# A change to a kernel

A Trainium2 kernel in Tile. Each change is traced through the code before it is run; then its result is given, and at the end why.

## The inputs

From the reference program:

~~~python
D_MODEL = 1024
BATCH = 1
SEQ = 512
DEPTH = 1
DEC_BATCH = 8
DEC_SEQ = 8
PAST_LEN = 256
PAGE_SIZE = 128
RWKV_HEADS = 8
RWKV_HEAD = 64
RWKV_W = RWKV_HEADS * RWKV_HEAD
DECAY_RANK = 64
AAA_RANK = 64
GATE_RANK = 160
RWKV_GN_EPS = 64e-5
NSA_HEADS = 8
NSA_KV = 2
HEAD_DIM = 64
HPG = NSA_HEADS // NSA_KV
NSA_W = NSA_HEADS * HEAD_DIM
KV_W = NSA_KV * HEAD_DIM
L_CMP = 32
D_CMP = 16
CMP_HID = 128
L_SEL = 64
N_SEL = 16
WINDOW = 512
Q_BLK = 128
ROT_DIM = HEAD_DIM // 4
ROPE_THETA = 500000.0
D_FF = -(-8 * D_MODEL // (3 * 256)) * 256
NORM_EPS = 1e-6
NEG = -1e30
FORCE = 1e6
RWKV_COLS = 3 * RWKV_W + DECAY_RANK + AAA_RANK + GATE_RANK
NSA_COLS = NSA_W + 6 * KV_W + 3 * NSA_HEADS
IN_COLS = RWKV_COLS + NSA_COLS + 2 * D_MODEL
RWKV_SPLITS = (RWKV_W, RWKV_W + DECAY_RANK, 2 * RWKV_W + DECAY_RANK, 3 * RWKV_W + DECAY_RANK, 3 * RWKV_W + DECAY_RANK + AAA_RANK)
NSA_SPLITS = tuple(NSA_W + i * KV_W for i in range(7))
kernel_name = 'rwkv7_nsa_gated_hybrid_step'
~~~

## The kernel

This version passes the check below. Parts that the changes do not touch are left out, as marked.

~~~python
import math
from contextlib import ExitStack
from itertools import cycle
from collections import deque
import numpy as np
import concourse.bass as bass
import concourse.tile as tile
from concourse import mybir
from concourse._compat import with_exitstack
F32 = mybir.dt.float32
F32R = mybir.dt.float32r
BF16 = mybir.dt.bfloat16
# ... lines 13 to 17 left out
T = 512
DB = 8
DT = 8
TS = DB * DT
NTOK = T + TS
# ... lines 23 to 30 left out
C_Q, C_KC, C_VC, C_KS, C_VS, C_KW, C_VW, C_GN = 1824, 2336, 2464, 2592, 2720, 2848, 2976, 3104
C_GR, C_GA = 3128, 4152
def shape_constants():
    p = np.arange(128)
    f = np.float32
    ident = np.eye(128, dtype=f)
# ... lines 37 to 40 left out
    same = (s[:, None] // 8 == s[None, :] // 8).astype(f)
# ... lines 42 to 56 left out
    scan = np.ones((128, NTOK), f)
    scan[:, 0:T:64] = 0.0
    scan[:, T::DT] = 0.0
# ... lines 60 to 77 left out
    for pr in range(4):
        sel[b[:, pr] * 8 + t, pr, r] = 1.0
    hsel = (np.arange(8)[None, :] == h[:, None]).astype(f)
    bm = (np.arange(8)[None, :] == ((r % 64) // 8)[:, None]).astype(f)
    return {
        "k_mat": mat,
        "k_tab": tab,
        "k_cmp": cmp_p,
        "k_smn": smn,
        "k_smc": smc,
# ... lines 88 to 95 stand in the diff
    MM = nc.tensor.matmul
    TR = nc.tensor.transpose
    V = nc.vector
    A = nc.scalar
    G = nc.gpsimd
    n_names = [0]
    scratch = ctx.enter_context(tc.tile_pool(name="scratch", bufs=1, space=bass.MemoryType.DRAM))
    def nm(s):
        n_names[0] += 1
        return f"{s}_{n_names[0]}"
# ... lines 106 to 109 left out
            self.p = self.cm.__enter__()
        def close(self):
            self.cm.__exit__(None, None, None)
        def t(self, cols, name, tag=None, bufs=1, dt=F32):
            return self.p.tile([128, cols], dt, name=nm(name), tag=tag or name, bufs=bufs)
# ... lines 115 to 121 stand in the diff
    def f(ap):
        return ap.bitcast(F32)
    def dma(out, in_, eng=None):
        (eng or nc.sync).dma_start(out, in_)
    def tt(e, out, a, b, op):
        e.tensor_tensor(out, a, b, op)
    def bc(ap, shape):
        return ap.to_broadcast(shape)
    def half(a):
        return slice(a * HALF, (a + 1) * HALF)
    base = Pool("base")
    ident, vec, dvec, cst = base.t(128, "ident"), base.t(64, "vec"), base.t(16, "dvec"), base.t(4, "cst")
    ones_r = base.t(128, "ones_r", dt=F32R)
    npow = base.t(32, "npow")
    c_eps, c_ln = (cst[:, i:i + 1] for i in range(2))
    def C(cols=NTOK, name="c", dt=F32):
        return base.t(592, name, "c", 3, dt)[:, 0:cols]
    def tiny(name="tiny"):
        return base.t(48, name, "tiny", 8)
    mat = base.t(512, "mat")
    bones = mat[:, 0:128]
    gmask = (mat[:, 128:256], mat[:, 256:384])
    kcmp, khb = base.t(132, "kcmp"), base.t(16, "khb")
    ident_b, causal_b = base.t(128, "ident_b", dt=BF16), base.t(128, "causal_b", dt=BF16)
    gt = base.t(120, "gt")
    held = Pool("held")
    yr = [held.t(NTOK, "yr", "yr", 4) for _ in range(4)]
    slots = Pool("slots")
    def narrow(tag, name, cols=NTOK, dt=F32):
        p = held if tag in ("o4", "o5", "o6", "o7") else slots
        return p.t(NTOK, name, tag, 1, dt)[:, 0:cols]
    def wide(tag, name, cols=2 * NTOK, dt=F32):
        return slots.t(2 * NTOK, name, tag, 1, dt)[:, 0:cols]
    def block(tag, name, dt=F32):
        return slots.t(10 * NTOK, name, tag, 1, dt)
    hx = [(narrow(f"h{2 * k}", "hh", dt=F32R), narrow(f"h{2 * k + 1}", "hl", dt=F32R)) for k in range(8)]
    scanm, tw, g0, g1 = (narrow(n_, n_) for n_ in ("scanm", "tw", "g0", "g1"))
    wdec, wg0, wg1 = (slots.t(512, n_) for n_ in ("wdec", "wg0", "wg1"))
# ... lines 160 to 174 left out
    vrow, vrow2 = base.t(128, "vrow", "vrow"), x_two[:, 2048:2176]
    shrow = [x_two[:, 0:1024], x_two[:, 1024:1920]]
    V.memset(vrow2[0:64], 0.0)
    for t_ in shrow:
        G.memset(t_[0:8], 0.0)
    for b0, ap in ((0, I["g_mix"][0]), (8, I["g_ffn"][0])):
# ... lines 181 to 184 left out
    for b0 in (C_R, C_K, C_V):
# ... lines 186 to 194 left out
        for b0, name in ((V_W0, "rwkv_w0"), (V_A0, "rwkv_a0"), (V_KK, "rwkv_k_k"), (V_KA, "rwkv_k_a"),
                         (V_LNW, "rwkv_ln_w"), (V_LNB, "rwkv_ln_b")):
# ... lines 197 to 252 left out
    def wsplit(fill, n):
        raw = base.t(1024, "wraw", "wraw", 2)
        fill(raw)
        hi, lo = base.t(1024, "whi", "whi", 2, F32R), base.t(1024, "wlo", "wlo", 2, F32R)
        A.copy(hi[:, 0:n], raw[:, 0:n])
        tt(V, lo[:, 0:n], raw[:, 0:n], f(hi[:, 0:n]), ALU.subtract)
        return hi, lo
    def wcols(src, pieces, kt=8):
        def fill(raw):
            r = raw[:, 0:kt * 128].rearrange("p (k c) -> p k c", c=128)
            for (c0, off, n) in pieces:
                dma(r[:, :, off:off + n], src[:, c0:c0 + n].rearrange("(k p) c -> p k c", p=128))
# ... lines 265 to 268 left out
    def mm3(pt, ws, xs, c, first=True, last=True):
# ... lines 270 to 282 left out
    def split_act(src, hi, lo, scale=None, e=None):
# ... lines 284 to 323 left out
        A.activation(g0, x, AF.Tanh, scale=0.5)
# ... lines 325 to 328 left out
        pt, p2 = PS("ps"), PS("ps")
# ... lines 330 to 338 left out
    tiles, have = deque(), {}
# ... lines 340 to 355 left out
        for n_, b0, new in (("k", 7, lambda: narrow("o0", f"k{i}")), ("r", 3, lambda: narrow("o7", f"r{i}")),
                            ("v", 11, lambda: C(name="v"))):
# ... lines 358 to 365 left out
        inv.extend(wide(x, x) for x in ("im", "iw"))
        bks.extend(wide(x, x) for x in ("bk0", "bk1"))
    def rw_state_tiles(i):
        t_ = state[i % 2]
        S = {"i": i, "par": i % 2, "ct": f"c{i % 2}"}
# ... lines 371 to 380 left out
        A.activation(k2, k, AF.Square, scale=vc(V_KK + i))
        th, a = narrow("o3", "th"), narrow("o4", "a")
# ... lines 383 to 391 left out
        A.activation(en, cum, AF.Exp, scale=KAPPA)
        ec, em = cum, th
        A.activation(ec, cum, AF.Exp, scale=-KAPPA)
        A.activation(em, th, AF.Exp, scale=-KAPPA)
        G.tensor_scalar(kk, k, vc(V_KK + i), None, ALU.mult)
        small_mm([(bones, k2)], lambda c, ss: V.tensor_scalar(k2[:, c], ss, 1e-24, None, ALU.max))
        A.activation(k2, k2, AF.Ln, scale=2.0 ** 20)
        A.activation(k2, k2, AF.Exp, bias=c_ln, scale=-0.5)
        tt(V, kk, kk, k2, ALU.mult)
        G.tensor_scalar(k2, a, vc(V_KA + i), dvec[:, 8 + i:9 + i], ALU.mult, ALU.add)
        kh, ba = k, a
# ... lines 403 to 447 left out
    def rw_inverse(S):
# ... lines 449 to 476 left out
        for t_ in (S["b1"][64:128], S["wt"][64:96]):
            tc.add_manual_dep(G.memset(t_, 0.0).ins, S["scaled"].ins.name, ORDER, reason="behind the scalings")
# ... lines 479 to 546 left out
        pt = PS(S["ct"])
# ... lines 548 to 552 left out
    def rw_samples(S, i):
        ag, gb, bt, sv, lam, par, ct = (S[x] for x in ("ag", "gb", "bt", "sv", "lam", "par", "ct"))
        G.memset(sv[0:64, 8], 0.0)
        yb = S["yb"].rearrange("p (j x) -> p j x", x=128)
# ... lines 557 to 572 left out
        for h in range(2):
            MM(qy[64:128, h * 64:h * 64 + 64], lhsT=gb[0:64, 8, h], rhs=sv[0:64, 8, h], start=False, stop=True,
               skip_group_check=True)
# ... lines 576 to 594 left out
    def rw_chain(S, i):
# ... lines 596 to 598 left out
        yb = S["yb"].rearrange("p (j x) -> p j x", x=128)
        cct = slots.t(640, "cct", f"cc{par}")
        ccs = cycle([cct[:, x * 128:x * 128 + 128] for x in range(5)])
        def cc(name):
            return next(ccs)
        def two(ap):
            return ap.rearrange("p (h i) -> p h i", i=64)
        for c in range(8):
# ... lines 607 to 616 left out
            with tc.high_priority():
                for h in range(2):
                    i_ = MM(qy[0:64, 128 + h * 64:192 + h * 64], lhsT=bt[:, c, h], rhs=sv[:, c, h], start=False, stop=True,
                            skip_group_check=True)
# ... lines 621 to 626 left out
                for h in range(2):
                    MM(qy[64:128, h * 64:h * 64 + 64], lhsT=gb[0:64, c, h], rhs=sv[0:64, c, h], start=False, stop=True,
                       skip_group_check=True)
                A.copy(yb[(c % 2) * 64:(c % 2) * 64 + 64, c // 2], qy[64:128, 0:128])
            anchor[0] = i_
            pull(PULL[i])
        rw_samples(S, i)
        pf = PS(ct)
        TR(pf[:, 0:64], fin[0:64], ident[0:64, 0:64])
        fo = cc("fo")
        A.copy(fo[:, 0:64], pf[:, 0:64])
        dma(O["p_rwkv"][0, 0][2 * i:2 * i + 2].rearrange("h i j -> (h i) j"), fo[:, 0:64])
        st = slots.t(32, "gnst", "gnst", 2)
        y3 = yb.rearrange("p j (h i) -> p (j h) i", i=64)
        V.tensor_reduce(st[:, 0:10], y3, AX.X, ALU.add)
        V.tensor_scalar(st[:, 0:10], st[:, 0:10], -1.0 / 64, None, ALU.mult)
        tt(V, y3, y3, bc(st[:, 0:10, None], [128, 10, 64]), ALU.add)
        sq = slots.t(640, "gnsq", "ye")
        A.activation(sq.rearrange("p (j x) -> p j x", x=128), yb, AF.Square)
        V.tensor_reduce(st[:, 10:20], sq.rearrange("p (h i) -> p h i", i=64), AX.X, ALU.add)
        G.tensor_scalar(st[:, 10:20], st[:, 10:20], 1.0 / 64, GN_EPS, ALU.mult, ALU.add)
        tt(G, st[:, 20:30], st[:, 10:20], npow[:, 0:10], ALU.pow)
        tt(V, y3, y3, bc(st[:, 20:30, None], [128, 10, 64]), ALU.mult)
        p2, pt = PS(ct), PS(ct)
        TR(p2[:, 0:64], yb[0:64, 4], ident[0:64, 0:64])
        for j in range(4):
            TR(pt[:, j * 128:j * 128 + 128], yb[:, j], ident)
        y = slots.t(640, f"yT{i}", "ye")[:, 0:NTOK]
        A.activation(y[:, 0:T], pt, AF.Identity, bias=vc(V_LNB + i), scale=vc(V_LNW + i))
        A.activation(y[:, T:NTOK], p2[:, 0:64], AF.Identity, bias=vc(V_LNB + i), scale=vc(V_LNW + i))
        tt(G, y, y, yr[i], ALU.add)
        cols = slice(i * 128, i * 128 + 128)
        small_mm([(wg0[:, cols], g0), (wg1[0:32, cols], g1[0:32])],
# ... lines 660 to 666 stand in the diff
            A.copy(st[0:m], pt[0:m, 0:128])
            for ti in range(t0, t0 + n):
                for (c0, off, w) in RP[ti]:
                    r0 = (ti - t0) * 9
                    dma(O["p_shift"][0, :, c0:c0 + w], st[r0:r0 + 1, off:off + w])
                    dma(O["s_shift"][0, :, c0:c0 + w], st[r0 + 1:r0 + 9, off:off + w])
    N = {}
    SHUF = list(range(8, 16)) + list(range(8)) + list(range(16, 32))
    def rope(raw, out, tmp):
        V.stream_shuffle(tmp, raw, SHUF)
        tt(V, tmp, tmp, N["sin"], ALU.mult)
        tt(G, out, raw, N["cos"], ALU.mult)
        tt(V, out, out, tmp, ALU.add)
    nsp = scratch.tile([10, 128, NTOK], F32, name="nsp", tag="nsp", bufs=1)
    NS = [[(C_KS, 0, 128)], [(C_VS, 0, 128)], [(C_KW, 0, 128)], [(C_VW, 0, 128)], [(C_KC, 0, 128)], [(C_VC, 0, 128)]]
    NS += [[(C_Q + i * 64, 0, 64), (C_Q + (i + 4) * 64, 64, 64)] for i in range(4)]
    def project(j):
        def evac(cs, pt):
            t_ = half_tile("nsp")
            A.mul(t_, pt, 0.125) if j > 5 else A.copy(t_, pt)
            dma(nsp[j][:, cs], t_)
        return proj(NS[j], evac)
    def projected(j, t_):
        dma(t_, nsp[j])
        return t_
    def to_tokens(x, main, last, name, j):
        pt, p2 = PS("ps"), PS("ps")
        for b in range(4):
            TR(pt[:, b * 128:b * 128 + 128], x[:, b * 128:b * 128 + 128], ident)
        TR(p2[0:64, 0:128], x[:, T:NTOK], ident)
        A.copy(main, pt)
        A.copy(last[0:64], p2[0:64, 0:128])
        dma(O[f"p_{name}"][0, 0].rearrange("(b p) k g d -> p b k (g d)", p=128)[:, :, j],
            main.rearrange("p (b c) -> p b c", c=128))
        o = O[f"s_{name}"][0].rearrange("b t k g d -> b t k (g d)")
        if name == "win":
            for b in range(8):
                dma(o[b, 256:264, j], last[b * 8:b * 8 + 8])
        else:
# ... lines 706 to 877 stand in the diff
            for q in range(2):
                mk = kcmp[:, (2 * x + q) * 32:(2 * x + q) * 32 + 32]
                tt(G, s4[:, q], s4[:, q], bc(mk[:, None, :], [128, 8, 32]), ALU.add)
            s3 = scs[x].rearrange("p (h n) -> p h n", n=32)
            V.tensor_reduce(st[:, 0:16], s3, AX.X, ALU.max, negate=True)
            tt(G, s3, s3, bc(st[:, 0:16, None], [128, 16, 32]), ALU.add)
            A.activation(scs[x], scs[x], AF.Exp)
            V.tensor_reduce(st[:, 16:32], s3, AX.X, ALU.add)
            V.reciprocal(st[:, 16:32], st[:, 16:32])
            for q in range(2):
                gvx = gt4[:, 2 * x + q, :, 0].rearrange("p (g i) -> p i g", g=2)
                V.scalar_tensor_tensor(st[:, 32 + 8 * q:40 + 8 * q].rearrange("p (i g) -> p i g", g=2), gvx,
                                       kcmp[:, 128 + 2 * x + q:129 + 2 * x + q],
# ... lines 891 to 907 stand in the diff
        for bi, name in ((1, "slc"), (2, "win")):
# ... lines 909 to 915 stand in the diff
                    nk = (qt + 1) * 128
                    pS = PS("pS", "pS")
                    MM(pS[:, 0:nk], lhsT=qs[:, qt * 128:qt * 128 + 128], rhs=kh[:, 0:nk], start=True, stop=False,
                       skip_group_check=True)
# ... lines 920 to 928 stand in the diff
                                    ALU.mult, ALU.mult)
                    pT = PS("pT", "pT")
                    for kt in range(qt + 1):
                        TR(pT[:, kt * 128:kt * 128 + 128], P[:, kt * 128:kt * 128 + 128], ident)
                    for m in range(hf + 1):
# ... lines 934 to 936 left out
                        src = pT[:, m * 256:m * 256 + n * 128].rearrange("p (k q) -> p k q", k=n)
                        oh = pth[m].rearrange("p (k q) -> p k q", k=2)[:, 0:n, q * 128:q * 128 + 128]
                        ol = ptl[m].rearrange("p (k q) -> p k q", k=2)[:, 0:n, q * 128:q * 128 + 128]
                        split_act(src, oh, ol)
                for kt in range(2 * hf + 2):
                    m, kk = kt // 2, kt % 2
                    q0 = 128 if kt == 2 * hf + 1 else 0
                    c0 = hf * 256 + q0
# ... lines 945 to 960 stand in the diff
        pg = PS("sT")
        for q in range(4):
            MM(pg[:, q * 24:q * 24 + 24], lhsT=sel[0:64, q * 128:q * 128 + 128], rhs=gv[0:64, 4], start=True, stop=True)
        gm = C(96, name="gm")
        gs = base.t(12, "gs")
        for q in range(4):
            tt(V, gm[:, q * 24:q * 24 + 24].rearrange("p (h b) -> p h b", b=3),
               pg[:, q * 24:q * 24 + 24].rearrange("p (h b) -> p h b", b=3), bc(khb[:, 0:8, None], [128, 8, 3]), ALU.mult)
        V.tensor_reduce(gs.rearrange("p (q b) -> p q b", b=3), gm.rearrange("p (q h b) -> p q b h", h=8, b=3), AX.X, ALU.add)
        ya = narrow("o2", "ysa", 512)
# ... lines 971 to 977 stand in the diff
            return P
        smb = {}
        for n_, w in (("k_smc", 512), ("k_smn", 256)):
            sm_ = C(w, name="smask")
# ... lines 982 to 1017 stand in the diff
                    MM(pS[b2 * 64:b2 * 64 + 64, 0:256], lhsT=N["qbr"][:, (2 * q + b2) * 64:(2 * q + b2) * 64 + 64],
                       rhs=kT[:, b2 * 256:b2 * 256 + 256], start=True, stop=True, skip_group_check=True)
                MM(pS[:, 256:320], lhsT=N["qbr"][:, q * 128:q * 128 + 128], rhs=br["kr"][:, T:NTOK], start=True, stop=False,
                   skip_group_check=True)
                MM(pS[:, 256:320], lhsT=ident_b, rhs=smb["k_smn"][:, q * 64:q * 64 + 64], start=False, stop=True,
                   skip_group_check=True)
                P = softmax(pS[:, 0:320], 320, q, bi)
                pT = PS("sT", "pT")
                for j in range(2):
                    TR(pT[:, j * 128:j * 128 + 128], P[:, j * 128:j * 128 + 128], ident)
                TR(pT[0:64, 256:384], P[:, 256:320], ident)
                PT = slots.t(512, "sPT", next(sPT_tags))[:, 0:384]
                A.copy(PT[:, 0:256], pT[:, 0:256])
                A.copy(PT[0:64, 256:384], pT[0:64, 256:384])
                MM(po[:, q * 128:q * 128 + 128], lhsT=br["vtok"][0:64, 4], rhs=PT[0:64, 256:384], start=q == 0, stop=False,
# ... lines 1033 to 1042 stand in the diff
                yv = ya[q].rearrange("p (b g t h) -> p b g t h", b=8, g=2, t=8)[:, :, g, :, i]
                G.tensor_scalar(N["yf"][i][q, T:NTOK].rearrange("p (b t) -> p b t", t=8), yv, 1.0, None, ALU.mult)
    gsp = scratch.tile([16, 128, NTOK], F32, name="gsp", tag="gsp", bufs=1)
    def gate(c):
        def evac(cs, pt):
            t_ = half_tile("gate")
            A.activation(t_, pt, AF.Tanh, scale=0.5)
            dma(gsp[c][:, cs], t_)
        return proj([((C_GR if c < 8 else C_GA) + (c % 8) * 128, 0, 128)], evac)
    def br_weights(src, c2, permuted):
        def fill(raw):
            r = raw.rearrange("p (k c) -> p k c", c=256)
            cols = slice(c2 * 256, c2 * 256 + 256)
            if permuted:
                v = src.rearrange("(g i d) c -> g d i c", g=2, i=4)
                for g in range(2):
                    dma(r[g * 64:g * 64 + 64], v[g][:, :, cols])
            else:
                dma(r, src[:, cols].rearrange("(k p) c -> p k c", p=128))
        hi, lo = wsplit(fill, 1024)
        return [[(hi[:, k * 256 + x * 128:k * 256 + x * 128 + 128], lo[:, k * 256 + x * 128:k * 256 + x * 128 + 128])
                 for k in range(4)] for x in range(2)]
    def merge_all(mp):
        sp = []
        for ys in (yr, N["yf"]):
            sp.append([])
            for y in ys:
                hi, lo = mp.t(NTOK, "yh", "ysp", 16, F32R), mp.t(NTOK, "yl", "ysp", 16, F32R)
                split_act(y, hi, lo)
                sp[-1].append((hi, lo))
        out = []
        for c2 in range(4):
            wr = br_weights(I["w_br_rwkv"][0], c2, False)
            wn = br_weights(I["w_br_nsa"][0], c2, True)
            for x in range(2):
                c = c2 * 2 + x
                ts_ = []
                for k, ws in enumerate((wr[x], wn[x])):
                    t_ = mp.t(NTOK, "gt", "gtile", 4)
# ... lines 1082 to 1089 left out
    def residual(xpool, x2p):
        xt2 = [load_x(xpool.t(1024, "xt", "xt", 5), j) for j in range(5)]
        x2 = []
        for k in range(8):
# ... lines 1094 to 1097 left out
            t_ = x2p.t(NTOK, "x2", "x2", 8)
# ... lines 1099 to 1122 left out
        A.activation(rs, rs, AF.Exp, scale=-0.5)
        return h2, rs
    def ffn(fp, h2, rs, x2):
        act = []
        for j in range(NFF):
# ... lines 1128 to 1132 left out
            up = C(name="up")
# ... lines 1134 to 1141 left out
    def down_finish(fp, act, x2):
# ... lines 1143 to 1145 left out
        for c in range(8):
# ... lines 1147 to 1157 left out
            for (j0, j1) in ((0, 2), (2, 4), (4, 5)):
# ... lines 1159 to 1163 left out
                src = pt[0:n, 0:w * 128].rearrange("p (j c) -> p j c", j=w)
# ... lines 1165 to 1168 left out
        for j in range(5):
# ... lines 1170 to 1175 left out
            else:
                A.mul(o[0:n, j], o[0:n, j], st[0:n, 16:17])
            if j < 4:
                dma(O["y_prompt"][0, j * 128:(j + 1) * 128], o[:, j])
            else:
                dma(O["y_sample"].rearrange("b t d -> (b t) d"), o[0:64, j])
# ... lines 1182 to 1187 left out
    spare = iter([project(j) for j in range(10)] + [gate(c) for c in range(16)])
    def spares(n):
        tiles.extend(g_ for _, g_ in zip(range(n), spare))
    def ops(i):
        S = rw_state_tiles(i)
# ... lines 1193 to 1196 left out
    for i in range(4):
        pair_tiles(i)
        if i == 1:
            spares(FILL[0])
        if i == 2:
            spares(FILL[1])
    spares(26)
    S_of = [ops(0), ops(1)]
    def fold(i):
        with tc.high_priority():
            rw_merge_inverse(S_of[i])
# ... lines 1208 to 1213 stand in the diff
            fold(i + 1)
# ... lines 1215 to 1231 stand in the diff
    xpool = Pool("xt")
    x2 = residual(xpool, x2p)
    mrg = merge_all(mp)
    xpool.close()
    held.close()
# ... lines 1237 to 1248 left out
    base.close()
_OUT = [
# ... lines 1251 to 1253 left out
    ("s_cmp", (1, 8, 8, 2, 2, 64)), ("s_slc", (1, 8, 8, 2, 2, 64)), ("s_win", (1, 8, 264, 2, 2, 64)),
    ("s_rwkv", (1, 8, 8, 64, 64)), ("s_shift", (1, 8, 1824)),
]
def kernel(**inputs):
# ... lines 1258 to 1260 left out
    arrays, ins, outs = {}, {}, {}
    named = {k: np.ascontiguousarray(v) for k, v in inputs.items()}
    named.update(shape_constants())
    for name, a in named.items():
        key = f"in_{name}"
        arrays[key] = a
        ins[name] = nc.dram_tensor(key, a.shape, mybir.dt.from_np(a.dtype), kind="ExternalInput").ap()
    for name, shape in _OUT:
        outs[name] = nc.dram_tensor(f"out_{name}", shape, F32, kind="ExternalOutput").ap()
# ... lines 1270 to 1274 left out
~~~

## The check

Each version is built for the chip and then run in the instruction-level simulator with its race detector on. The run must end, and the outputs must be finite and agree with the reference within bounds. A version can fail by a data race, a semaphore race, a deadlock, NaN or inf, wrong values, a read of memory that it has not written, or a refusal by the build. The simulator fills memory that was never written with NaN and refuses most reads of bytes that still belong to an earlier tile. Tile gives a tile its slot at its first write; tiles of one tag take their slots in the order in which the code first writes them, while other ready work may be reordered; a deadlock over slots is found when the kernel is built.

## Change 1, to the kernel above

~~~diff
--- before.py
+++ after.py
@@ -88,8 +88,9 @@
         "k_sel": sel.reshape(64, 512),
         "k_hb": np.concatenate([hsel, bm], 1).astype(f),
     }
-FILL = (10, 0, 8, 1)
-PULL = (3, 3, 3, 3)
+FILL = (8, 0, 8, 8)
+PULL = (4, 4, 4, 4)
+TURNS = "hshsaAsbBShs3ssshshsshsshshss"
 @with_exitstack
 def tile_hybrid_step(ctx: ExitStack, tc: tile.TileContext, I: dict, O: dict):
     nc = tc.nc
@@ -115,7 +116,7 @@
     psum = Pool("psum", space=bass.MemoryType.PSUM)
     banks = {t_: cycle(b) for t_, b in {
         "pd": (0, 1), "ps": (2, 3), "c0": (4, 5), "c1": (6, 7),
-        "pS": (0, 1), "sS": (2,), "sT": (3,), "pT": (4, 5), "acc": (6,), "sacc": (7,),
+        "pS": (0, 1), "pT": (4, 5), "acc": (2,), "pc": (3,), "sS": (7,), "sT": (7,), "sacc": (6,),
         "pdf": (0, 1, 2, 3), "pss": (4, 5), "psf": (6, 7)}.items()}
     def PS(tag, name="ps"):
         return psum.p.tile([128, 512], F32, name=nm(name), tag=f"b{next(banks[tag])}", bufs=1)
@@ -660,7 +661,7 @@
                  lambda c, pg: tt(V, yr[i][:, c], y[:, c], pg, ALU.mult), ct)
     def shift_out():
         for (t0, n) in ((0, 8), (8, 7)):
-            pt = PS("ps")
+            pt = PS("pc")
             m = n * 9
             TR(pt[0:m, 0:128], so[:, t0 * 9:t0 * 9 + m], ident)
             st = C(128, name="sho")
@@ -706,172 +707,195 @@
             dma(o.rearrange("b t k c -> (b t) k c")[:, j], last[0:64])
     def half_tile(name):
         return base.t(HALF, name, "ge", 2)
+    def key_stack(kr, g, kh, kl):
+        own, other = slice(g * 64, g * 64 + 64), slice(64 - g * 64, 128 - g * 64)
+        src = kr[own, 0:T]
+        A.copy(kh[own], src)
+        A.copy(kh[other], src)
+        tt(V, kl[own], src, f(kh[own]), ALU.subtract)
+        tt(V, kl[other], src, f(kh[own]), ALU.subtract)
+        return kh, kl
     def ns_project():
         for n_, i, tag in (("cos", 0, "scanm"), ("sin", 1, "tw")):
             N[n_] = narrow(tag, n_)
             dma(N[n_], I["k_tab"][i])
-        for bi, (name, ck, cv) in enumerate((("slc", C_KS, C_VS), ("win", C_KW, C_VW))):
+        for bi, name in enumerate(("slc", "win")):
             kr = projected(2 * bi, narrow(f"o{bi}", "kraw"))
             rope(kr, kr, C(name="ropet"))
-            to_tokens(kr, C(T, "ktok"), half_tile("ktok2")[:, 0:128], name, 0)
-            vr = projected(2 * bi + 1, C(name="vraw"))
-            vt = wide(f"bk{bi}", "vtok", 640)
-            to_tokens(vr, vt[:, 0:T], vt[:, T:640], name, 1)
-            N[name] = {"kr": kr, "vtok": vt.rearrange("p (b c) -> p b c", c=128)}
+            to_tokens(kr, C(T, "ktok"), C(128, "ktok2"), name, 0)
+            t_ = wide(("im", "iw")[bi], "kst", dt=F32R)
+            N[name] = {"kr": kr, "kst": [key_stack(kr, 0, t_[:, 0:T], t_[:, NTOK:NTOK + T])]}
         N["craw"] = []
         for j, c in enumerate((C_KC, C_VC)):
             raw = projected(4 + j, narrow(f"o{2 + j}", "craw"))
-            to_tokens(raw, C(T, "ktok"), half_tile("ktok2")[:, 0:128], "cmp", j)
+            to_tokens(raw, C(T, "ktok"), C(128, "ktok2"), "cmp", j)
             N["craw"].append(raw)
-        N["qraw"] = [projected(6 + i, narrow(f"o{4 + i}", "qraw")) for i in range(4)]
+        N["qr"] = []
+        for i in range(4):
+            qr = projected(6 + i, narrow(f"o{4 + i}", "qr"))
+            rope(qr, qr, C(name="ropet"))
+            N["qr"].append(qr)
     ZW = 164
     def page_ids():
         pt_i = base.p.tile([1, 16], I32, name="ptab", tag="ptab", bufs=1)
         dma(pt_i, I["page_table"].rearrange("(o b) p -> o (b p)", o=1))
         N["ptab"] = pt_i
+    def page_index(i):
+        return nc.sync.value_load(N["ptab"][0:1, i:i + 1], min_val=0, max_val=I["cache_cmp_kv"].shape[1] - 1)
     def load_page(dst, cache, i):
-        v = nc.sync.value_load(N["ptab"][0:1, i:i + 1], min_val=0, max_val=cache.shape[0] - 1)
+        v = page_index(i)
         dma(dst, cache[bass.ds(v, 1)].rearrange("o t k g d -> (o t) (k g d)"))
-    def ns_cmp():
-        outs = []
-        zts = block("X", "z", F32R)
-        cpages = cycle((("yb0", 640), ("cc0", 640), ("zt0", 512)))
+    def ns_cmp_start():
+        N["cp"] = [slots.t(w, "cpages", tag) for tag, w in [(x, NTOK) for x in ("scanm", "tw", "h8", "h9", "h10", "h11")] +
+                   [("cc1", 640), ("yb1", 640)]]
+        N["w2"] = [N["cp"][2 + c][:, 512:576] for c in range(2)]
+        for k in range(8):
+            cmp_pages(k)
+        N["pe"] = []
+        pr = base.t(128, "per", "vrow")
         for c in range(2):
-            zt_ = zts
-            zh, zl = (zt_[:, x * 16 * ZW:(x + 1) * 16 * ZW].rearrange("p (l g n) -> p l g n", l=8, g=2) for x in range(2))
-            for z in (zh, zl):
-                G.memset(f(z[:, :, :, 162:164]), 0.0)
-            def put(src, n0, n):
-                for g in range(2):
-                    own = slice(g * 64, g * 64 + 64)
-                    sv_ = src[own].rearrange("p (n l two) -> p two l n", l=8, two=2)
-                    for x in range(2):
-                        o = slice(x * 64, x * 64 + 64)
-                        A.copy(zh[o, :, g, n0:n0 + n], sv_[:, x])
-                        tt(G if x == g else V, zl[o, :, g, n0:n0 + n], sv_[:, x], f(zh[o, :, g, n0:n0 + n]), ALU.subtract)
-            put(N["craw"][c][:, 0:T], 0, 32)
-            for b0 in range(0, 8, 2):
-                tag, w = next(cpages)
-                pages = slots.t(w, "cpages", tag)[:, 0:512].rearrange("p (i x) -> p i x", i=4)
-                for j in range(4):
-                    load_page(pages[:, j], I["cache_cmp_kv"][0][:, :, c:c + 1], b0 * 2 + j)
-                pt = PS("ps")
-                for j in range(4):
-                    TR(pt[:, j * 128:j * 128 + 128], pages[:, j], ident)
-                stg = C(512, name="stg")
-                A.copy(stg, pt)
-                put(stg, 32 + 16 * b0, 32)
-            pr_ = C(128, name="per")
-            dma(pr_[0:16], I["nsa_pe_cmp"][0, c].rearrange("(l two) d -> l (two d)", two=2))
-            pp = PS("ps")
-            TR(pp[:, 0:16], pr_[0:16], ident[0:16, 0:16])
+            pr_ = pr[c * 32:c * 32 + 16]
+            dma(pr_, I["nsa_pe_cmp"][0, c].rearrange("(l two) d -> l (two d)", two=2))
+            dma(N["w2"][c], I["nsa_w_cmp2"][0, c])
+            pp = PS("pc")
+            TR(pp[:, 0:16], pr_, ident[c * 32:c * 32 + 16, c * 32:c * 32 + 16])
             pe_ = tiny("pe_")
             A.copy(pe_[:, 0:16], pp[:, 0:16])
-            pv_ = pe_[:, 0:16].rearrange("p (x l) -> p l x", x=2)
+            N["pe"].append(pe_)
+    def cmp_pages(k):
+        for i in (2 * k, 2 * k + 1):
+            dst = N["cp"][k][i % 2 * 64:i % 2 * 64 + 64, 0:512].rearrange("p (kg two d) -> two p kg d", two=2, d=64)
+            v = page_index(i)
+            src = I["cache_cmp_kv"][0][bass.ds(v, 1)].rearrange("o (p two) k g d -> two (o p) (k g) d", two=2)
+            for x in range(2):
+                dma(dst[x], src[x])
+    def cmp_build(c):
+        zt_ = block("Y", "z", F32R)
+        zh, zl = (zt_[:, x * 16 * ZW:(x + 1) * 16 * ZW].rearrange("p (l g n) -> p l g n", l=8, g=2) for x in range(2))
+        for z in (zh, zl):
+            G.memset(f(z[:, :, :, 162:164]), 0.0)
+        def put(pt, n0):
+            src = pt.rearrange("p (g n l) -> p g n l", g=2, l=8)
+            oh, ol = (z[:, :, :, n0:n0 + 32].rearrange("p l g n -> p g n l") for z in (zh, zl))
+            A.copy(oh, src)
+            tt(V, ol, src, f(oh), ALU.subtract)
+        pt = PS("pc")
+        for g in range(2):
+            for x in range(2):
+                MM(pt[x * 64:x * 64 + 64, g * 256:g * 256 + 256], lhsT=ident[:, g * 64:g * 64 + 64],
+                   rhs=N["craw"][c][:, x:T:2], start=True, stop=True)
+        put(pt, 0)
+        for k in range(4):
+            pt = PS("pc")
+            for j in range(2):
+                pages = N["cp"][2 * k + j][:, 0:512].rearrange("p (k g c) -> p k g c", k=2, g=2)
+                for g in range(2):
+                    TR(pt[:, (g * 2 + j) * 128:(g * 2 + j) * 128 + 128], pages[:, c, g], ident)
+            put(pt, 32 + 32 * k)
+        pv_ = N["pe"][c][:, 0:16].rearrange("p (x l) -> p l x", x=2)
+        for g in range(2):
+            A.copy(zh[:, :, g, 160:162], pv_)
+            tt(V, zl[:, :, g, 160:162], pv_, f(zh[:, :, g, 160:162]), ALU.subtract)
+        N["z", c] = zh, zl
+    def cmp_hidden(c):
+        zh, zl = N["z", c]
+        ph = PS("pc")
+        po = ph[:, 0:324].rearrange("p (g n) -> p g n", g=2)
+        w1 = I["nsa_w_cmp1"][0, c].rearrange("(k two) d h -> (two d) k h", two=2)
+        for hf in range(2):
+            def fill(raw, hf=hf):
+                dma(raw.rearrange("p (k c) -> p k c", c=128), w1[:, hf * 8:hf * 8 + 8])
+            wh, wl = wsplit(fill, 1024)
+            for l in range(8):
+                sl_ = slice(l * 128, l * 128 + 128)
+                for j, (w, z) in enumerate(((wh, zh), (wh, zl), (wl, zh))):
+                    MM(po, lhsT=w[:, sl_], rhs=z[:, l, :, hf:hf + 162], start=hf == 0 and l == 0 and j == 0,
+                       stop=hf == 1 and l == 7 and j == 2)
+        bias = tiny("cb")
+        V.tensor_copy(bias[:, 0:1], po[:, 0, 160:161])
+        V.tensor_scalar(bias[:, 1:2], bias[:, 0:1], 0.5, None, ALU.mult)
+        th = slots.t(640, "cth", "ye")
+        th, hb = (th[:, x * 320:x * 320 + 320].rearrange("p (g n) -> p g n", g=2) for x in range(2))
+        A.activation(th, po[:, :, 0:160], AF.Tanh, bias=bias[:, 1:2], scale=0.5)
+        V.tensor_scalar(hb, po[:, :, 0:160], bias[:, 0:1], None, ALU.add)
+        V.scalar_tensor_tensor(hb, th, 1.0, hb, ALU.add, ALU.mult)
+        ho = hb
+        w2 = N["w2"][c]
+        if c == 0:
+            kbd, kcs = base.t(64, "kbd"), base.t(128, "kcs")
+            pk = PS("pc")
             for g in range(2):
-                A.copy(zh[:, :, g, 160:162], pv_)
-                tt(V, zl[:, :, g, 160:162], pv_, f(zh[:, :, g, 160:162]), ALU.subtract)
-            ph = PS("ps")
-            po = ph[:, 0:324].rearrange("p (g n) -> p g n", g=2)
-            w1 = I["nsa_w_cmp1"][0, c].rearrange("(k two) d h -> (two d) k h", two=2)
-            for hf in range(2):
-                def fill(raw, hf=hf):
-                    dma(raw.rearrange("p (k c) -> p k c", c=128), w1[:, hf * 8:hf * 8 + 8])
-                wh, wl = wsplit(fill, 1024)
-                for l in range(8):
-                    sl_ = slice(l * 128, l * 128 + 128)
-                    for j, (w, z) in enumerate(((wh, zh), (wh, zl), (wl, zh))):
-                        MM(po, lhsT=w[:, sl_], rhs=z[:, l, :, hf:hf + 162], start=hf == 0 and l == 0 and j == 0,
-                           stop=hf == 1 and l == 7 and j == 2)
-            bias = tiny("cb")
-            V.tensor_copy(bias[:, 0:1], po[:, 0, 160:161])
-            V.tensor_scalar(bias[:, 1:2], bias[:, 0:1], 0.5, None, ALU.mult)
-            th = C(324, name="cth")
-            A.activation(th, ph[:, 0:324], AF.Tanh, bias=bias[:, 1:2], scale=0.5)
-            hb = C(324, name="chb")
-            V.tensor_scalar(hb, ph[:, 0:324], bias[:, 0:1], None, ALU.add)
-            V.scalar_tensor_tensor(hb, th, 1.0, hb, ALU.add, ALU.mult)
-            outs.append(hb.rearrange("p (g n) -> p g n", g=2))
-            w2 = half_tile("w2")[:, 0:64]
-            dma(w2, I["nsa_w_cmp2"][0, c])
-            ho = outs[c]
-            if c == 0:
-                kbd, kcs = base.t(64, "kbd"), base.t(128, "kcs")
-                pk = PS("ps")
-                for g in range(2):
-                    MM(pk[g * 64:g * 64 + 64, 0:160], lhsT=w2, rhs=ho[:, g, 0:160], start=True, stop=True)
-                G.memset(kbd, 0.0)
-                for g in range(2):
-                    q = slice(g * 64, g * 64 + 64)
-                    A.mul(kbd[q, g * 32:g * 32 + 32], pk[q, 0:32], 0.5)
-                A.mul(kcs, pk[:, 32:160], 0.5)
-                N["kbd"], N["kcs"] = kbd, kcs
-            else:
-                vcc, vcs = base.t(128, "vcc", dt=F32R), base.t(128, "vcs")
-                pv2 = PS("ps")
-                for j in range(4):
-                    MM(pv2[j * 32:j * 32 + 32, 0:64], lhsT=ho[:, j % 2, 0:32], rhs=w2, start=True, stop=True)
-                A.mul(vcc[:, 0:64], pv2[:, 0:64], 0.5)
-                V.scalar_tensor_tensor(vcc[:, 64:128], pv2[:, 0:64], 0.5, f(vcc[:, 0:64]), ALU.mult, ALU.subtract)
-                pv3 = PS("ps")
-                for g in range(2):
-                    MM(pv3[:, g * 64:g * 64 + 64], lhsT=ho[:, g, 32:160], rhs=w2, start=True, stop=True)
-                A.mul(vcs, pv3[:, 0:128], 0.5)
-                N["vcc"], N["vcs"] = vcc, vcs
-    def key_stack(bi, kr):
-        out = []
-        for g in range(2):
-            own, other = slice(g * 64, g * 64 + 64), slice(64 - g * 64, 128 - g * 64)
-            kh, kl = (narrow(f"h{4 + 4 * bi + 2 * g + x}", "kst", T, F32R) for x in range(2))
-            src = kr[own, 0:T]
-            A.copy(kh[own], src)
-            A.copy(kh[other], src)
-            tt(V, kl[own], src, f(kh[own]), ALU.subtract)
-            tt(V, kl[other], src, f(kh[own]), ALU.subtract)
-            out.append((kh, kl))
-        return out
+                MM(pk[g * 64:g * 64 + 64, 0:160], lhsT=w2, rhs=ho[:, g, 0:160], start=True, stop=True)
+            G.memset(kbd, 0.0)
+            for g in range(2):
+                q = slice(g * 64, g * 64 + 64)
+                A.mul(kbd[q, g * 32:g * 32 + 32], pk[q, 0:32], 0.5)
+            A.mul(kcs, pk[:, 32:160], 0.5)
+            N["kbd"], N["kcs"] = kbd, kcs
+        else:
+            vcs = base.t(128, "vcs")
+            pv2 = PS("pc")
+            for j in range(4):
+                MM(pv2[j * 32:j * 32 + 32, 0:64], lhsT=ho[:, j % 2, 0:32], rhs=w2, start=True, stop=True)
+            vcc = slots.t(640, "vcc", "ye", 1, F32R)[:, 0:256]
+            G.memset(f(vcc), 0.0)
+            for j in range(4):
+                q, g = slice(j * 32, j * 32 + 32), j % 2 * 64
+                vh, vl = vcc[q, g:g + 64], vcc[q, 128 + g:192 + g]
+                A.mul(vh, pv2[q, 0:64], 0.5)
+                V.scalar_tensor_tensor(vl, pv2[q, 0:64], 0.5, f(vh), ALU.mult, ALU.subtract)
+            pv3 = PS("pc")
+            for g in range(2):
+                MM(pv3[:, g * 64:g * 64 + 64], lhsT=ho[:, g, 32:160], rhs=w2, start=True, stop=True)
+            A.mul(vcs, pv3[:, 0:128], 0.5)
+            N["vcc"], N["vcs"] = vcc, vcs
     def value_cat(bi, vtok):
-        v5 = N["Y"][:, bi * 1024:bi * 1024 + 1024].rearrange("p (b g x d) -> p b g x d", b=4, g=2, x=2)
+        v5 = N["V"][:, bi * 1024:bi * 1024 + 1024].rearrange("p (b g x d) -> p b g x d", b=4, g=2, x=2)
         for b in range(4):
             src = vtok[:, b].rearrange("p (g d) -> p g d", g=2)
             A.copy(v5[:, b, :, 0], src)
             tt(V, v5[:, b, :, 1], src, f(v5[:, b, :, 0]), ALU.subtract)
         return v5
     def ns_operands():
-        N["qr"] = []
-        N["X"], N["Y"] = block("X", "pct", F32R), block("Y", "vcat", F32R)
-        N["pt"] = cycle([(t_[:, 0:512], t_[:, 512:1024]) for t_ in [N["Y"][:, x * 1024:x * 1024 + 1024] for x in (2, 3, 4)] +
-                         [N["X"][:, x * 1024:x * 1024 + 1024] for x in (2, 3, 4)]] +
-                        [tuple(slots.t(640, "pt", f"{x}{k}", 1, F32R)[:, 0:512] for k in range(2)) for x in ("cc", "yb")])
-        for i in range(4):
-            qr = narrow(f"h{i}", "qr")
-            rope(N["qraw"][i], qr, narrow(f"h{14 + i % 2}", "ropet"))
-            N["qr"].append(qr)
-            if i == 0:
-                for bi, name in enumerate(("slc", "win")):
-                    N[name]["kst"] = key_stack(bi, N[name]["kr"])
-                    N[name]["vcat"] = value_cat(bi, N[name]["vtok"])
+        st = slots.t(288, "ast", "invt")
+        N["ast"] = cycle([st[:, x * 4:x * 4 + 4] for x in range(64)])
+        N["V"] = block("X", "vcat", F32R)
+        N["pt"] = [(t_[:, 0:512], t_[:, 512:1024]) for t_ in [N["V"][:, x * 1024:x * 1024 + 1024] for x in (2, 3, 4)]]
+        for bi, name in enumerate(("slc", "win")):
+            vr = projected(2 * bi + 1, C(name="vraw"))
+            vt = wide(f"bk{bi}", "vtok")
+            N.setdefault("vt", []).append(vt)
+            to_tokens(vr, vt[:, 0:T], vt[:, T:640], name, 1)
+            N[name]["vtok"] = vt[:, 0:640].rearrange("p (b c) -> p b c", c=128)
+            N[name]["vcat"] = value_cat(bi, N[name]["vtok"])
+    def ns_operands_rest():
+        for bi, name in enumerate(("slc", "win")):
+            t_ = [narrow(f"h{4 + 2 * bi + x}", "kst", T, F32R) for x in range(2)]
+            N[name]["kst"].append(key_stack(N[name]["kr"], 1, *t_))
+        N["qraw"] = [projected(6 + i, narrow(f"h{i}", "qraw")) for i in range(4)]
+        qbu, qbr = narrow("h12", "qbu", 512), narrow("h13", "qbr", 512)
+        N["qbu"], N["qbr"] = qbu, qbr
+        G.memset(qbr, 0.0)
+        G.memset(qbu, 0.0)
+        for (src, dst) in ((N["qr"], qbr), (N["qraw"], qbu)):
+            for i in range(4):
+                for g in range(2):
+                    q = slice(g * 64, g * 64 + 64)
+                    dv = dst[q].rearrange("p (b g t h) -> p b g t h", b=8, g=2, t=8)[:, :, g, :, i]
+                    G.tensor_scalar(dv, src[i][q, T:NTOK].rearrange("p (b t) -> p b t", t=8), 1.0, None, ALU.mult)
     def ns_cmp_softmax():
-        qbu, qbr = narrow("h12", "qbu", 512), narrow("h13", "qbr", 512)
-        G.memset(qbu, 0.0)
-        G.memset(qbr, 0.0)
-        N["qbu"], N["qbr"] = qbu, qbr
-        scs = [narrow(f"h{14 + x}", "csc", 512) for x in range(2)]
+        scs = [narrow(x, "csc", 512) for x in ("h8", "h9")]
+        N["pct_"] = block("Y", "pct", F32R)
         for i in range(4):
             raw = N["qraw"][i]
-            pc = PS("sT")
+            pc = PS("pc")
             for t4 in range(4):
                 MM(pc[:, t4 * 64:t4 * 64 + 64], lhsT=raw[:, t4 * 128:t4 * 128 + 128], rhs=N["kbd"], start=True, stop=True)
             for x in range(2):
                 A.copy(scs[x].rearrange("p (q i n) -> p q i n", q=2, i=4)[:, :, i],
                        pc[:, x * 128:x * 128 + 128].rearrange("p (q n) -> p q n", q=2))
-            for (src, dst) in ((raw, qbu), (N["qr"][i], qbr)):
-                for g in range(2):
-                    q = slice(g * 64, g * 64 + 64)
-                    dv = dst[q].rearrange("p (b g t h) -> p b g t h", b=8, g=2, t=8)[:, :, g, :, i]
-                    G.tensor_scalar(dv, src[q, T:NTOK].rearrange("p (b t) -> p b t", t=8), 1.0, None, ALU.mult)
         gt4 = gt.rearrange("p (j h b) -> p j h b", h=8, b=3)
-        pcT = [(t_[:, 0:T], t_[:, T:2 * T]) for t_ in (N["X"][:, x * 1024:x * 1024 + 1024] for x in range(2))]
+        pcT = [(t_[:, 0:T], t_[:, T:2 * T]) for t_ in (N["pct_"][:, x * 1024:x * 1024 + 1024] for x in range(2))]
         for x in range(2):
             s4 = scs[x].rearrange("p (q h n) -> p q h n", q=2, h=8)
             st = tiny("cst")
@@ -891,17 +915,21 @@
                                        st[:, 16 + 8 * q:24 + 8 * q].rearrange("p (i g) -> p i g", g=2), ALU.mult, ALU.mult)
             tt(G, s3, s3, bc(st[:, 32:48, None], [128, 16, 32]), ALU.mult)
             for ta in range(2):
-                pt = PS("sT")
+                pt = PS("pc")
                 for q in range(2):
                     TR(pt[:, q * 128:q * 128 + 128], scs[x][:, q * 256 + ta * 128:q * 256 + ta * 128 + 128], ident)
                 split_act(pt[:, 0:256], pcT[ta][0][:, x * 256:x * 256 + 256], pcT[ta][1][:, x * 256:x * 256 + 256])
         N["pct"] = pcT
-    P_tags, qs_tags = cycle(("zt0", "zt1", "s00", "s01")), cycle(("g0", "g1"))
+    P_tags, qs_tags = cycle((("zt0", 512), ("h14", NTOK), ("h15", NTOK), ("wdec", 512))), cycle(("cc0", "yb0"))
+    n_pt = [0]
+    def next_pt():
+        n_pt[0] += 1
+        return N["pt"][n_pt[0] % len(N["pt"])]
     def ns_head(h):
         g, i = h // 4, h % 4
         own, other = slice(g * 64, g * 64 + 64), slice(64 - g * 64, 128 - g * 64)
         qr = N["qr"][i]
-        qs = narrow(next(qs_tags), "qst", T, F32R)
+        qs = slots.t(640, "qst", next(qs_tags), 1, F32R)[:, 0:T]
         A.copy(qs[own], qr[own, 0:T])
         tt(V, qs[other], qr[own, 0:T], f(qs[own]), ALU.subtract)
         po = PS("acc", "acc")
@@ -909,7 +937,7 @@
             br = N[name]
             kh, kl = br["kst"][g]
             for hf in range(2):
-                ptx = [next(N["pt"]) for _ in range(hf + 1)]
+                ptx = [next_pt() for _ in range(hf + 1)]
                 pth, ptl = ([t_[x] for t_ in ptx] for x in range(2))
                 for q in range(2):
                     qt = hf * 2 + q
@@ -920,9 +948,10 @@
                     MM(pS[:, 0:nk], lhsT=qs[:, qt * 128:qt * 128 + 128], rhs=kl[:, 0:nk], start=False, stop=False,
                        skip_group_check=True)
                     MM(pS[:, qt * 128:nk], lhsT=ident_b, rhs=causal_b, start=False, stop=True, skip_group_check=True)
-                    st = tiny("ast")
+                    st = next(N["ast"])
                     V.tensor_reduce(st[:, 0:1], pS[:, 0:nk], AX.X, ALU.max, negate=True)
-                    P = slots.t(T, "P", next(P_tags))
+                    tag, w = next(P_tags)
+                    P = slots.t(w, "P", tag)
                     A.activation(P[:, 0:nk], pS[:, 0:nk], AF.Exp, bias=st[:, 0:1], accum_out=st[:, 1:2])
                     V.reciprocal(st[:, 2:3], st[:, 1:2])
                     G.tensor_scalar(P[:, 0:nk], P[:, 0:nk], st[:, 2:3], gv[:, qt, h * 3 + bi:h * 3 + bi + 1],
@@ -945,16 +974,20 @@
                     lv = br["vcat"][:, kt, g].rearrange("p x d -> p (x d)")
                     for j, ptx in enumerate((pth, ptl)):
                         MM(po[:, c0:hf * 256 + 256], lhsT=lv, rhs=ptx[m][:, kk * 256 + q0:kk * 256 + 256],
-                           start=name == "slc" and hf == 0 and kt == 0 and j == 0, stop=False, skip_group_check=True)
-        qd = 32 * (2 * (i % 2) + g)
-        for j in range(2):
-            MM(po, lhsT=N["vcc"][qd:qd + 32], rhs=N["pct"][i // 2][j][qd:qd + 32], start=False, stop=j == 1,
-               skip_group_check=True)
-        up = slots.t(640, "up", "ye")[:, 0:T]
-        A.copy(up[0:64], po[64:128])
-        tt(V, N["yf"][i][own, 0:T], up[0:64], po[0:64], ALU.add)
-    kT_tags, sP_tags = cycle(("h14", "h15")), cycle(("scanm", "tw", "o3"))
-    sPT_tags = cycle(("wdec", "wg0"))
+                           start=name == "slc" and hf == 0 and kt == 0 and j == 0,
+                           stop=name == "win" and hf == 1 and kt == 3 and j == 1, skip_group_check=True)
+        A.copy(qr[own, 0:T], po[64:128])
+        tt(V, qr[own, 0:T], qr[own, 0:T], po[0:64], ALU.add)
+    def ns_compressed(i):
+        po = PS("pS", "acc")
+        for g in range(2):
+            q = slice(64 * (i % 2) + 32 * g, 64 * (i % 2) + 32 * g + 32)
+            p_ = N["pct"][i // 2]
+            for j, (x, y) in enumerate(((0, 0), (0, 1), (1, 0))):
+                MM(po, lhsT=N["vcc"][q, x * 128:x * 128 + 128], rhs=p_[y][q], start=g == 0 and j == 0, stop=g == 1 and j == 2)
+        tt(V, N["qr"][i][:, 0:T], N["qr"][i][:, 0:T], po, ALU.add)
+    kT_tags, sP_tags = cycle(("s00", "s01")), cycle((("g0", NTOK), ("g1", NTOK), ("zt1", 512)))
+    sPT_tags = cycle(("wg0", "wg1"))
     def ns_sample():
         sel = C(512, name="sel")
         dma(sel[0:64], I["k_sel"])
@@ -971,7 +1004,8 @@
         def softmax(pS, n, q, b):
             st = slots.t(8, "sst", "sst", 4)
             V.tensor_reduce(st[:, 0:1], pS, AX.X, ALU.max, negate=True)
-            P = narrow(next(sP_tags), "sP", n)
+            tag, w = next(sP_tags)
+            P = slots.t(w, "sP", tag)[:, 0:n]
             A.activation(P, pS, AF.Exp, bias=st[:, 0:1], accum_out=st[:, 1:2])
             V.reciprocal(st[:, 2:3], st[:, 1:2])
             G.tensor_scalar(P, P, st[:, 2:3], gs[:, q * 3 + b:q * 3 + b + 1], ALU.mult, ALU.mult)
@@ -982,36 +1016,23 @@
             dma(sm_, I[n_])
             smb[n_] = base.t(w, n_, dt=BF16)
             V.tensor_copy(smb[n_], sm_)
-        po = PS("sacc", "acc")
-        for q in range(4):
-            pS = PS("sS", "pS")
-            MM(pS[:, 0:128], lhsT=N["qbu"][:, q * 128:q * 128 + 128], rhs=N["kcs"], start=True, stop=False)
-            MM(pS[:, 0:128], lhsT=ident_b, rhs=smb["k_smc"][:, q * 128:q * 128 + 128], start=False, stop=True)
-            P = softmax(pS[:, 0:128], 128, q, 0)
-            pT = PS("sT", "pT")
-            TR(pT[:, 0:128], P, ident)
-            PT = slots.t(512, "sPT", next(sPT_tags))[:, 0:384]
-            A.copy(PT[:, 0:128], pT[:, 0:128])
-            MM(po[:, q * 128:q * 128 + 128], lhsT=N["vcs"], rhs=PT[:, 0:128], start=True, stop=True)
-        A.copy(ya, po)
         for bi, name in ((1, "slc"), (2, "win")):
             br = N[name]
             po = PS("sacc", "acc")
             for q in range(4):
-                pages = wide("iw" if q % 2 else "im", "pages", 1024).rearrange("p (i x) -> p i x", i=4)
-                if name == "slc":
-                    for i in range(4):
-                        load_page(pages[:, i], I["cache_slc_kv"][0], 4 * q + i)
-                else:
-                    for b2 in range(2):
-                        pg2 = pages[:, 2 * b2:2 * b2 + 2]
-                        b = 2 * q + b2
-                        dma(pg2, I["cache_win_kv"][0, b].rearrange("(x p) k g d -> p x (k g d)", p=128))
-                        dma(O["s_win"][0, b, 0:256].rearrange("(x p) k g d -> p x (k g d)", p=128), pg2)
+                pages = [t_[:, 640:1152].rearrange("p (i x) -> p i x", i=2) for t_ in N["vt"]]
+                for b2 in range(2):
+                    b = 2 * q + b2
+                    if name == "slc":
+                        for i in range(2):
+                            load_page(pages[b2][:, i], I["cache_slc_kv"][0], 2 * b + i)
+                    else:
+                        dma(pages[b2], I["cache_win_kv"][0, b].rearrange("(x p) k g d -> p x (k g d)", p=128))
+                        dma(O["s_win"][0, b, 0:256].rearrange("(x p) k g d -> p x (k g d)", p=128), pages[b2])
                 pk = PS("sT")
                 for j in range(4):
-                    TR(pk[:, j * 128:j * 128 + 128], pages[:, j, 0:128], ident)
-                kT = narrow(next(kT_tags), "kT", 512)
+                    TR(pk[:, j * 128:j * 128 + 128], pages[j // 2][:, j % 2, 0:128], ident)
+                kT = slots.t(512, "kT", next(kT_tags))
                 A.copy(kT, pk)
                 pS = PS("sS", "pSs")
                 for b2 in range(2):
@@ -1033,10 +1054,27 @@
                    skip_group_check=True)
                 for b2 in range(2):
                     for j in range(2):
-                        MM(po[:, q * 128 + b2 * 64:q * 128 + b2 * 64 + 64], lhsT=pages[:, 2 * b2 + j, 128:256],
+                        MM(po[:, q * 128 + b2 * 64:q * 128 + b2 * 64 + 64], lhsT=pages[b2][:, j, 128:256],
                            rhs=PT[:, j * 128 + b2 * 64:j * 128 + b2 * 64 + 64], start=False, stop=True,
                            skip_group_check=True)
-            tt(V, ya, ya, po, ALU.add)
+                yield
+            if bi == 1:
+                A.copy(ya, po)
+            else:
+                tt(V, ya, ya, po, ALU.add)
+        po = PS("sacc", "acc")
+        for q in range(4):
+            pS = PS("sS", "pS")
+            MM(pS[:, 0:128], lhsT=N["qbu"][:, q * 128:q * 128 + 128], rhs=N["kcs"], start=True, stop=False)
+            MM(pS[:, 0:128], lhsT=ident_b, rhs=smb["k_smc"][:, q * 128:q * 128 + 128], start=False, stop=True)
+            P = softmax(pS[:, 0:128], 128, q, 0)
+            pT = PS("sT", "pT")
+            TR(pT[:, 0:128], P, ident)
+            PT = slots.t(512, "sPT", next(sPT_tags))[:, 0:384]
+            A.copy(PT[:, 0:128], pT[:, 0:128])
+            MM(po[:, q * 128:q * 128 + 128], lhsT=N["vcs"], rhs=PT[:, 0:128], start=True, stop=True)
+            yield
+        tt(V, ya, ya, po, ALU.add)
         for i in range(4):
             for g in range(2):
                 q = slice(g * 64, g * 64 + 64)
@@ -1208,6 +1246,11 @@
             rw_fold_inverse(S_of[i])
     fold(0)
     for i in range(4):
+        if i == 2:
+            page_ids()
+            ns_project()
+        if i == 3:
+            ns_operands()
         pull(16 * FILL[i])
         rw_chain(S_of[i], i)
         if i < 3:
@@ -1215,17 +1258,28 @@
         if i < 2:
             S_of.append(ops(i + 2))
     pull(1000)
-    page_ids()
-    ns_project()
+    ns_cmp_start()
+    ns_operands_rest()
+    N["yf"] = N["qr"]
+    heads = iter(range(8))
+    smp = ns_sample()
+    def samples(n):
+        for _ in range(n):
+            next(smp, None)
+    def ring_one():
+        N["pt"].append(tuple(slots.t(640, "pt", f"{x}1", 1, F32R)[:, 0:512] for x in ("cc", "yb")))
+    def ring_more():
+        t_ = N["pct_"]
+        N["pt"] += [(t_[:, x * 1024:x * 1024 + 512], t_[:, x * 1024 + 512:x * 1024 + 1024]) for x in (2, 3, 4)]
+    step = {"h": lambda: ns_head(next(heads)), "s": lambda: samples(1), "a": lambda: cmp_build(0), "A": lambda: cmp_hidden(0),
+            "b": lambda: cmp_build(1), "B": lambda: cmp_hidden(1), "S": ns_cmp_softmax,
+            "1": ring_one, "3": ring_more}
+    for x in TURNS:
+        step[x]()
     shift_out()
-    ns_cmp()
-    ns_operands()
-    ns_cmp_softmax()
-    N["yf"] = N["qraw"]
+    samples(100)
     for i in range(4):
-        for g in range(2):
-            ns_head(g * 4 + i)
-    ns_sample()
+        ns_compressed(i)
     slots.close()
     x2p = Pool("x2", "right")
     mp = Pool("m", "right")
~~~

### Trace

1. The diff, hunk by hunk.
- FILL, PULL and the new TURNS: scheduling constants only.
- Bank table: "acc" moves to bank 2, "pc" is new on 3, "sS" and "sT" share 7, "sacc" takes 6.
- `shift_out`: its transpose goes through "pc".
- Projection: `key_stack` is rewritten, V rows are loaded later, q is roped in place in o4 to o7, the keys of g = 0 go into im/iw.
- Compression: split into `ns_cmp_start`, `cmp_pages`, `cmp_build`, `cmp_hidden`. Tags used: scanm, tw, h8 to h11, cc1, yb1, "Y", "ye", bank 3.
- `ns_operands`, `ns_operands_rest`, `ns_cmp_softmax`: tags X, invt, bk0/bk1, h0 to h9, h12, h13, Y.
- `ns_head`, `ns_compressed`: P and qst tags change, and the compressed term leaves the head.
- `ns_sample`: becomes a generator, with the compressed branch last.
- Main loop: NSA projection enters before chains 2 and 3, then TURNS drives the rest.

2. TURNS, by hand: h s h s a A s b B S h s 3 s s s h s h s s h s s h s h s s. There are 8 "h", which matches `iter(range(8))`. There are 15 "s"; the generator yields 4 + 4 + 4 = 12 times, and `next(smp, None)` absorbs the rest. "1" never occurs, so `ring_one` is unused. "3" comes after "S", so `N["pct_"]` exists by then. The counts agree.

3. `ya = narrow("o2", ...)` is created on the first "s", while o2 still carries `N["craw"][0]`. Can ya displace it too early? The slot is given at the first write, `A.copy(ya, po)`, reached on the fifth `next`, which is turn 14. `cmp_build(0)` reads craw[0] at turn 5, `cmp_build(1)` reads craw[1] (o3) at turn 8. Every reader of o2 precedes the write, so this closes.

4. Bank 7 now serves "sS" and "sT", one slot. In a slc trip: pk is transposed into, `A.copy(kT, pk)` reads it out; pS is then filled and read by `softmax`; then pT is filled and read by two `A.copy`. No tile of bank 7 is read after the next one is begun. The accumulator po sits in bank 6 across yields, and heads use 0, 1, 2, 4, 5. The compressed trips have the same sequence pS, softmax, pT, copy. Closes.

5. `cmp_build(c)`, bank 3. Each `pt = PS("pc")` is drained by `put` before the next tile. The z block has tag "Y" with one buffer: z for c = 1 is first written by `G.memset` at turn 8, and z for c = 0 is last read by the matmuls of `cmp_hidden(0)` at turn 6. No reader of the old block needs the new one.

The PE transpose of `pr_` starts at partition c*32 (0 or 32), with a matching `ident` slice. The first `put` takes craw columns `x:T:2`: 256 columns per g and x, giving a 512-column bank across g, and 32 groups of l = 8. Shapes agree.

6. `cmp_hidden(0)`. `ph = PS("pc")` holds 324 columns in bank 3. `th = slots.t(640, "cth", "ye")` is one tile split into two 320-column views, th and hb; `ho = hb`, hence ho is a view of the "ye" tile. In the c == 0 arm `pk = PS("pc")` takes bank 3 after `V.tensor_scalar(hb, po...)` and `A.activation(th, ...)` have drained ph. The matmuls read ho, and `A.mul` drains pk to kbd and kcs, which live in base under their own tags. Nothing there asks for "ye" again. c = 0 finishes and "ye" is released.

7. `cmp_hidden(1)` starts the same way: a new "cth" tile in "ye", with ho a view of it. Now the else arm, in code order:
- `pv2 = PS("pc")`, four matmuls with `lhsT=ho[:, j % 2, 0:32]`: reads of the cth tile, bank 3 filled.
- `vcc = slots.t(640, "vcc", "ye", 1, F32R)[:, 0:256]`, a second tile of tag "ye", one buffer.
- `G.memset(f(vcc), 0.0)`: vcc's first write, where it asks for its slot.
- `A.mul(vh, pv2[q, 0:64], 0.5)` and the `scalar_tensor_tensor` into vl: readers of pv2, writers of vcc.
- `pv3 = PS("pc")`, then `MM(pv3..., lhsT=ho[:, g, 32:160], ...)`: again a read of the cth tile.

8. Is the cth tile free when vcc needs the slot? The tag "ye" has bufs = 1, so the memset must wait until every accessor of cth is done. The last two accessors are the pv3 matmuls, which come after the memset in the code. They might still be issued early, since other ready work may be reordered. The question is whether they can become ready.

9. The pv3 matmuls write `PS("pc")`. `banks["pc"]` is `(3,)`, so its tag is "b3" with `bufs=1`, the same slot as pv2. pv3 can therefore take it only after pv2 is released. pv2's accessors include, for j = 0 to 3, `A.mul(vh, pv2[q, 0:64], 0.5)` and the V instruction into vl. Both write vcc, which has no slot until the memset gets one.

10. The ring, written out: vcc's memset waits for release of cth; release of cth waits for the pv3 matmuls (they read ho); the pv3 matmuls wait for release of pv2 in bank 3; release of pv2 waits for the A and V instructions that read it; those write vcc, behind vcc's memset.

Can the order of first writes break it? Tiles of a tag are taken in code order, so pv3 cannot pass pv2 in b3, and vcc cannot pass cth in "ye". Could ho be elsewhere? `hb` is rebuilt as `th[:, x * 320:...]` for x = 1, and the in-place `V.scalar_tensor_tensor(hb, th, 1.0, hb, ...)` keeps it in the same tile. Could the c = 1 branch be skipped? TURNS contains "B" once, at turn 9. No line closes the ring.

11. The replaced code gives a contrast on what changed: hb came from `C(...)`, a three-buffer tag, vcc from its own base tag, and "ps" alternated over banks 2 and 3. In the new code all three separations are gone at once.

12. Remaining places, briefly. `w2[1]` lives in columns 512 to 576 of the h9 page tile, read last by pv3; csc takes h9 only in "S", later. The head's P tags h14 and h15 do not meet h4 to h7. `ns_compressed` uses bank 0 or 1 after the heads, and its K range of 32 partitions starts at 0, 32, 64 or 96, which the Trainium skill lists as the row tiles. The left-out chain lines decide how early bk0, bk1 and X come free before chain 3, and no finding rests on them.

13. Weighing: the races and unwritten reads examined close by slot order or drain order. The ring of step 10 depends on no timing, holds for any schedule, and lies between two single-slot tags. The scheduler should find no ready instruction for "ye" or "b3" and report it while the kernel is being built, before any value is computed. The forecast is a deadlock over slots.

Verdict before the run: it deadlocks (chance of passing: 4 in 100).

### Result

The version deadlocked.

~~~text
DeadlockException: Deadlock detected!
Tile vcc_926_6646 (needed by I-6647, InstMemset from kernel.py::841) is waiting for a slot of tag 'ye' of pool 'slots' (bufs=1); all of that tag's slots are held by cth_923_6636.
Tile whi_1230_8281 (needed by I-8283, InstTensorCopy from kernel.py::258) is waiting for a slot of tag 'whi' of pool 'base' (bufs=2); all of that tag's slots are held by whi_1208_8138, whi_1211_8145.
Tile wraw_1251_8422 (needed by I-8423, InstDMACopy from kernel.py::126) is waiting for a slot of tag 'wraw' of pool 'base' (bufs=2); all of that tag's slots are held by wraw_1229_8279, wraw_1232_8285.
Tile ps_927_6656 (needed by I-6657, InstMatmult from kernel.py::849) is waiting for a slot of tag 'b3' of pool 'psum' (bufs=1); all of that tag's slots are held by ps_925_6641.
Tile pS_1097_7601 (needed by I-7602, InstMatmult from kernel.py::1068) is waiting for a slot of tag 'b7' of pool 'psum' (bufs=1); all of that tag's slots are held by pT_1095_7596.
Tile sPT_1096_7598 (needed by I-7599, InstTensorCopy from kernel.py::1074) is waiting for a slot of tag 'wg0' of pool 'slots' (bufs=1); all of that tag's slots are held by sPT_1060_7416.
If the tiles on a line above must be live at the same time, raise bufs= for their tag or give some of them another tag.
  line 1324, in kernel: with tile.TileContext(nc, schedule_with_timeline_sim=True) as tc:
~~~

## Why change 1 failed

Another version passed the same check. Against the failing version:

~~~diff
--- before.py
+++ after.py
@@ -834,6 +834,10 @@
             N["kbd"], N["kcs"] = kbd, kcs
         else:
             vcs = base.t(128, "vcs")
+            pv3 = PS("pc")
+            for g in range(2):
+                MM(pv3[:, g * 64:g * 64 + 64], lhsT=ho[:, g, 32:160], rhs=w2, start=True, stop=True)
+            A.mul(vcs, pv3[:, 0:128], 0.5)
             pv2 = PS("pc")
             for j in range(4):
                 MM(pv2[j * 32:j * 32 + 32, 0:64], lhsT=ho[:, j % 2, 0:32], rhs=w2, start=True, stop=True)
@@ -844,10 +848,6 @@
                 vh, vl = vcc[q, g:g + 64], vcc[q, 128 + g:192 + g]
                 A.mul(vh, pv2[q, 0:64], 0.5)
                 V.scalar_tensor_tensor(vl, pv2[q, 0:64], 0.5, f(vh), ALU.mult, ALU.subtract)
-            pv3 = PS("pc")
-            for g in range(2):
-                MM(pv3[:, g * 64:g * 64 + 64], lhsT=ho[:, g, 32:160], rhs=w2, start=True, stop=True)
-            A.mul(vcs, pv3[:, 0:128], 0.5)
             N["vcc"], N["vcs"] = vcc, vcs
     def value_cat(bi, vtok):
         v5 = N["V"][:, bi * 1024:bi * 1024 + 1024].rearrange("p (b g x d) -> p b g x d", b=4, g=2, x=2)
@@ -980,11 +980,9 @@
         tt(V, qr[own, 0:T], qr[own, 0:T], po[0:64], ALU.add)
     def ns_compressed(i):
         po = PS("pS", "acc")
-        for g in range(2):
-            q = slice(64 * (i % 2) + 32 * g, 64 * (i % 2) + 32 * g + 32)
-            p_ = N["pct"][i // 2]
-            for j, (x, y) in enumerate(((0, 0), (0, 1), (1, 0))):
-                MM(po, lhsT=N["vcc"][q, x * 128:x * 128 + 128], rhs=p_[y][q], start=g == 0 and j == 0, stop=g == 1 and j == 2)
+        q, p_ = slice(64 * (i % 2), 64 * (i % 2) + 64), N["pct"][i // 2]
+        for j, (x, y) in enumerate(((0, 0), (0, 1), (1, 0))):
+            MM(po, lhsT=N["vcc"][q, x * 128:x * 128 + 128], rhs=p_[y][q], start=j == 0, stop=j == 2)
         tt(V, N["qr"][i][:, 0:T], N["qr"][i][:, 0:T], po, ALU.add)
     kT_tags, sP_tags = cycle(("s00", "s01")), cycle((("g0", NTOK), ("g1", NTOK), ("zt1", 512)))
     sPT_tags = cycle(("wg0", "wg1"))
~~~

The `c == 1` arm of `cmp_hidden` closes a ring over two one-slot tags. `ho` is a view of the `cth` tile in "ye". `vcc = slots.t(640, "vcc", "ye", 1, F32R)` asks for the same slot at its first write, `G.memset(f(vcc), 0.0)`, while the `pv3` matmuls, later in the code, still read `ho[:, g, 32:160]`. `pv3 = PS("pc")` needs "b3", because `"pc": (3,)`. That slot is held by `pv2`, whose readers `A.mul(vh, pv2[q, 0:64], 0.5)` and the `scalar_tensor_tensor` write `vcc`. So vcc waits for cth, cth for pv3, pv3 for pv2, and pv2 for vcc.

The message names both waits: vcc_926 on cth_923, and ps_927 on ps_925. The deciding rule is that a one-slot tag passes on only after every accessor of its holder; the message shows its effect, two slots still held.

The "wg0" and "b7" lines are likely knock-on: the compressed sample branch needs `N["vcs"]`, which only `pv3` feeds. The "whi" and "wraw" lines are likely later work stuck behind.

The repair issues `pv3` and `A.mul(vcs, ...)` before `pv2` and deletes the later copy. The last read of `ho` then precedes vcc's memset, and pv3 is drained before pv2 needs bank 3. This cures the ring. The same diff also changes `ns_compressed` to matmuls over one 64-partition range in place of two 32-partition ranges; no line of the message concerns that part.

On a chip. The build stops while the instructions are being ordered, so no program exists and nothing reaches a chip.

The trace in hindsight. Steps 7 to 10 decided it; their ring matches the vcc_926 and ps_927 lines. Recounted: 8 "h", 15 "s", 12 yields, "B" at turn 9, and the write of `ya` at the fifth `next`, turn 14, all hold.

Step 12 stopped short. It placed the 32-partition ranges of `ns_compressed` on row tiles but did not test that both `g` write one `po` bank, which the Trainium skill's PSUM page warns about for different row tiles. Step 13's races that "close by slot order or drain order" do not cover it. That point is not run. Step 12 named left-out chain lines but rested nothing on them.

The result settles the slot ring only. The value and race questions stay open for this version.

To carry over. When a change moves a new tile into a one-slot tag whose holder is still read further down, list the holder's remaining readers and check whether each needs another one-slot tag, such as a single PSUM bank, that is freed only by instructions writing the new tile.
